# A change to a kernel

A Trainium2 kernel in Tile for eight cores. Each change is traced through the code before it is run; then its result is given, and at the end why.

## The inputs

From the reference program:

~~~python
D_MODEL = 1024
BATCH = 1
SEQ = 1024
DEPTH = 1
CHUNK = 128
SG_HEADS = 8
SG_WIDTH = D_MODEL
SG_HEAD_DIM = SG_WIDTH // SG_HEADS
CV_WIDTH = D_MODEL
CV_K = 31
FFN_DIM = 2816
FFN_K = 3
EPS = 1e-6
IN_COLS = 2 * SG_WIDTH + 2 * CV_WIDTH + 2 * D_MODEL
kernel_name = "hybrid_gmlp_conformer_convffn_encoder"
_drawn_inputs = setup_float32
def setup_float32(seed: int = 0) -> dict:
    key = jax.random.key(0)
    ks = jax.random.split(key, 20)
    f32 = jnp.float32
    L, D = DEPTH, D_MODEL
    def nrm(k, shape, scale):
        return jax.random.normal(k, shape, f32) * scale
    return {
        "x": jax.random.normal(ks[0], (BATCH, SEQ, D), f32),
        "norm1_g": 1.0 + nrm(ks[1], (L, D), 0.02),
        "w_in": nrm(ks[2], (L, D, IN_COLS), D ** -0.5),
        "sg_ln_g": 1.0 + nrm(ks[3], (L, SG_WIDTH), 0.02),
        "sg_ln_b": nrm(ks[4], (L, SG_WIDTH), 0.02),
        "sg_w": nrm(ks[5], (L, SG_HEADS, CHUNK, CHUNK), CHUNK ** -0.5),
        "sg_b": 1.0 + nrm(ks[6], (L, SG_HEADS, CHUNK), 0.1),
        "w_a_out": nrm(ks[7], (L, SG_WIDTH, D), SG_WIDTH ** -0.5),
        "cv_dw_w": nrm(ks[8], (L, CV_K, CV_WIDTH), CV_K ** -0.5),
        "cv_dw_b": nrm(ks[9], (L, CV_WIDTH), 0.02),
        "cv_ln_g": 1.0 + nrm(ks[10], (L, CV_WIDTH), 0.02),
        "cv_ln_b": nrm(ks[11], (L, CV_WIDTH), 0.02),
        "w_b_out": nrm(ks[12], (L, CV_WIDTH, D), CV_WIDTH ** -0.5),
        "w_o": nrm(ks[13], (L, D, D), D ** -0.5),
        "norm2_g": 1.0 + nrm(ks[14], (L, D), 0.02),
        "w_up": nrm(ks[15], (L, D, 2 * FFN_DIM), D ** -0.5),
        "ffn_dw_w": nrm(ks[16], (L, FFN_K, FFN_DIM), FFN_K ** -0.5),
        "ffn_dw_b": nrm(ks[17], (L, FFN_DIM), 0.02),
        "w_down": nrm(ks[18], (L, FFN_DIM, D), FFN_DIM ** -0.5),
        "final_g": 1.0 + nrm(ks[19], (D,), 0.02),
    }
def setup_float32(seed=0):
    import zlib
    import numpy as np
    out = dict(_drawn_inputs(seed))
    spreads = {}
    factors = {'norm1_g': 3.482,
     'sg_ln_g': 8.0,
     'sg_ln_b': 8.0,
     'cv_dw_b': 18.937,
     'cv_ln_g': 62.352,
     'cv_ln_b': 64.0,
     'norm2_g': 12.288,
     'ffn_dw_b': 16.894,
     'final_g': 8.047,
     'sg_b': 3.819}
    for name, (base, spread) in spreads.items():
        noise = np.random.default_rng([zlib.crc32(name.encode()), seed]).standard_normal(out[name].shape)
        drawn = base * np.exp(spread * noise) if base else spread * noise
        out[name] = __import__('jax').numpy.asarray(drawn.astype(out[name].dtype))
    for name, factor in factors.items():
        out[name] = (out[name] * factor).astype(out[name].dtype)
    return out
def setup_inputs():
    return {k: jnp.asarray(v).astype(jnp.bfloat16) for k, v in setup_float32(0).items()}
~~~

## The kernel

This version passes the check below.

~~~python
from contextlib import ExitStack
import concourse.bass as bass
import concourse.tile as tile
from concourse import mybir
from concourse.masks import make_identity
from concourse.replica_groups import get_cc_xor_peer_info
BF = mybir.dt.bfloat16
F32 = mybir.dt.float32
ACT = mybir.ActivationFunctionType
OP = mybir.AluOpType
ALL = ("core_a", "core_b", "hbm")
GROUPS = [list(range(8))]
P = 128
EPS = 1e-6
MB = [128, 128, 96]
def input_shard_spec():
    return {
        "cv_dw_w": (None, None, ALL),
        "cv_dw_b": (None, ALL),
        "ffn_dw_w": (None, None, ALL),
        "ffn_dw_b": (None, ALL),
        "x": (None, ALL, None),
        "w_down": (None, None, ("core_a", "core_b")),
        "final_g": (("core_a", "core_b"),),
    }
def kernel(tc: tile.TileContext, ins: dict, outs: list) -> None:
    nc = tc.nc
    out = outs[0]
    V, A, G, PE, SP = nc.vector, nc.scalar, nc.gpsimd, nc.tensor, nc.sync
    pid = SP.partition_id()
    with ExitStack() as ctx:
        sb = ctx.enter_context(tc.sbuf_pool(name="sb", bufs=1))
        ov = ctx.enter_context(tc.sbuf_pool(name="ov", bufs=1))
        rot = ctx.enter_context(tc.sbuf_pool(name="rot", bufs=2))
        ps = ctx.enter_context(tc.psum_pool(name="ps", bufs=6))
        pst = ctx.enter_context(tc.psum_pool(name="pst", bufs=2))
        ET = mybir.EngineType
        ctx.enter_context(tc.manual_schedule(engines={ET.PE, ET.Activation, ET.DVE, ET.SP, ET.Pool}))
        def after(dma, ins):
            tc.add_manual_dep(
                dma.ins,
                ins.ins.name,
                mybir.DependencyInfo(mybir.DependencyClass.Sync, mybir.DependencyReason.DATA),
                reason="pace",
            )
        def T(shape, dt, name):
            return sb.tile(list(shape), dt, name=name)
        def O(shape, dt, name, kb):
            return ov.tile(list(shape), dt, name=name, offset=int(kb * 1024))
        def MM(shape=(P, 512)):
            return ps.tile(list(shape), F32, tag="mm", name="mm")
        def TP():
            return pst.tile([P, 4, P], BF, tag="tp", name="tp")
        nrecv = T([P, 8, 1024], BF, "nrecv")
        uvrecv = T([P, 8, 256], BF, "uvrecv")
        grecv = T([P, 8, 256], BF, "grecv")
        crecv = T([P, 8, P], BF, "crecv")
        srecv = T([P, 8, 2], F32, "srecv")
        Rb = T([P, 8, P + 1], BF, "Rb")
        arecv = {(b, t): T([P, 8, P], BF, f"arecv{b}{t}") for b in range(3) for t in range(4)}
        res = T([P, 4, 257], F32, "res")
        wa, wb, wo = (T([P, 8, 1024], BF, n) for n in ("wa", "wb", "wo"))
        land = [w[:, :, c : c + 260] for w in (wa, wb) for c in (0, 512)]
        recvs = [t[:] for t in (nrecv, uvrecv, grecv, crecv, srecv, Rb, res, *arecv.values())] + land
        w_in = ins["w_in"]
        xo = T([P, 1024], BF, "xo")
        g1r = T([8, P], BF, "g1r")
        A.dma_start(out=xo[:, 0:512], in_=ins["x"][0, :, 0:512])
        A.dma_start(out=g1r[:], in_=ins["norm1_g"][0].rearrange("(k p) -> k p", p=P))
        SP.dma_start(out=xo[:, 512:1024], in_=ins["x"][0, :, 512:1024])
        win_ag = O([P, 8, 2, P], BF, "win_ag", 0)
        win_uv = O([P, 8, 256], BF, "win_uv", 4)
        win_gg = O([P, 8, 256], BF, "win_gg", 8)
        def wslice(c0, n, k0, k1):
            return w_in[0, k0 * P : k1 * P, bass.ds(pid * n + c0, n)].rearrange("(k p) c -> p k c", p=P)
        def load_ag(k0):
            ds = []
            for gi, c0 in ((1, 3072), (0, 2048)):
                ds.append(SP.dma_start(out=win_ag[:, k0 : k0 + 2, gi, :], in_=wslice(c0, 128, k0, k0 + 2)))
            return ds[0]
        load_ag(0)
        load_ag(2)
        taps = T([32, P], BF, "taps")
        G.memset(taps[:], 0.0)
        warm = T([P, 512], BF, "warm")
        V.memset(warm[:], 0.0)
        wact = T([P, 1], F32, "wact")
        V.memset(wact[:], 0.0)
        A.activation(wact[:], wact[:], ACT.Sqrt)
        ident = T([P, P], BF, "ident")
        make_identity(nc, ident[:])
        mhalf = T([P, 1], F32, "mhalf")
        G.memset(mhalf[:], -0.5)
        epst = T([P, 1], F32, "epst")
        G.memset(epst[:], EPS)
        ones = T([P, P], BF, "ones")
        G.memset(ones[:], 1.0)
        hT = O([P, 1056], BF, "hT", 26.5)
        G.memset(hT[:, 0:15], 0.0)
        G.memset(hT[:, 1039:1056], 0.0)
        def warmup(n, cols=512):
            pm = MM()
            for _ in range(n):
                PE.matmul(pm[:, 0:cols], warm[:, 0:P], warm[:, 0:cols], start=True, stop=True)
        PIECES = [(k, k + 1) for k in range(8)]
        nsems = len(PIECES) + 1 + 5 + 1 + 3 + 5 + 1 + 4
        with tc.collective(replica_groups=GROUPS, shared_outs=recvs, sems=nsems) as cc:
            sems = list(cc.sems)
            def send(dst, src, **kw):
                s = sems.pop()
                n = cc.remote_dma_broadcast_einops(dst, src, remote_sem=s, **kw)
                cc.wait_inc(s, n, acquire=[dst])
            def a2a(dst, src):
                send(dst, src, rearrange="R p S f -> S p R f")
            def ag(dst, src):
                send(dst, src, repeat="R p f -> S p R f")
            def rstd(ssq, n):
                t = rot.tile([P, 1], F32, name="rs_t")
                if n == 2:
                    G.tensor_scalar(t[:], ssq[:, 0:1], ssq[:, 1:2], EPS, OP.add, OP.add)
                else:
                    G.tensor_scalar(t[:], ssq[:, 0:1], EPS, None, OP.add)
                r = rot.tile([P, 1], F32, name="rs_r")
                G.tensor_tensor(r[:], t[:], mhalf[:], OP.pow)
                return r
            def sumsq(src, dst):
                junk = rot.tile([P, 512], BF, name="junk")
                j = junk[:] if len(src.shape) == 2 else junk[:].rearrange("p (q c) -> p q c", q=src.shape[1])
                A.activation(j, src, ACT.Square, scale=1.0 / 32, accum_out=dst)
            nsend = T([P, 8, P], BF, "nsend")
            nfl = nsend[:].rearrange("p a b -> p (a b)")
            def transposes(src, h):
                tp = TP()
                for k in range(4):
                    PE.transpose(tp[:, k, :], src[:, (h * 4 + k) * P : (h * 4 + k + 1) * P], ident[:])
                return tp
            def send_T(src, g, k0, k1):
                tp = TP()
                for k in range(k0, k1):
                    PE.transpose(tp[:, k - k0, :], src[:, k * P : (k + 1) * P], ident[:])
                return send_piece(tp, g, k0, k1)
            def send_piece(tp, g, k0, k1):
                e = V.tensor_tensor(
                    nsend[:, k0:k1, :],
                    tp[:, 0 : k1 - k0, :],
                    g[:, k0:k1].unsqueeze(2).to_broadcast([P, k1 - k0, P]),
                    OP.mult,
                )
                sl = slice(k0 * P, k1 * P)
                ag(nrecv[:, :, sl], nfl[:, sl])
                return e
            def row_of(r):
                dg = rot.tile([P, P], BF, name="dg", bufs=1)
                V.tensor_scalar(dg[:], ident[:], r[:], None, OP.mult)
                rs = rot.tile([P, P + 1], BF, name="rs_row", bufs=1)
                V.tensor_copy(rs[:, P : P + 1], r[:])
                pr = pst.tile([P, P], F32, tag="tp", name="pr")
                PE.matmul(pr[:], ones[:], dg[:], start=True, stop=True)
                rows.append(V.tensor_copy(rs[:, 0:P], pr[:]))
                return rs[:]
            rows = []
            def by4(v):
                return v.rearrange("p (r t) -> p r t", r=4)
            nr = nrecv[:].rearrange("p r (k t) -> p r k t", k=8)
            warmup(4)
            warmup(1, 256)
            pg = pst.tile([P, 8], BF, tag="tp", name="pg")
            PE.transpose(pg[:], g1r[:], ident[0:8, 0:8])
            g1 = T([P, 8], F32, "g1")
            V.tensor_copy(g1[:], pg[:])
            ss1 = T([P, 2], F32, "ss1")
            for i in range(2):
                sumsq(xo[:, i * 512 : (i + 1) * 512], ss1[:, i : i + 1])
            r1 = T([P, 1], F32, "r1")
            for k0, k1 in PIECES:
                e = send_T(xo, g1, k0, k1)
                if k0 < 7:
                    warmup(1, 192)
                if k0 == 2:
                    after(load_ag(4), e)
                if k0 == 5:
                    after(load_ag(6), e)
            A.dma_start(out=taps[0:31, :], in_=ins["cv_dw_w"][0])
            cvb = T([P, 1], BF, "cvb")
            A.dma_start(out=cvb[:], in_=ins["cv_dw_b"].rearrange("o c -> c o"))
            V.tensor_tensor(r1[:], ss1[:, 0:1], ss1[:, 1:2], OP.add)
            A.activation(r1[:], r1[:], ACT.Sqrt, bias=epst[:])
            A.activation(wact[:], mhalf[:], ACT.Gelu_apprx_tanh)
            V.reciprocal(r1[:], r1[:])
            wsc = MM((P, 4, 8))
            for b in range(4):
                for j in range(4):
                    PE.matmul(
                        wsc[32 * j : 32 * j + 32, b, :],
                        taps[:, 32 * b : 32 * b + 32],
                        ident[0:32, 8 * j : 8 * j + 8],
                        start=True,
                        stop=True,
                        tile_position=(0, 32 * j),
                    )
            e4 = T([P, 32], BF, "e4")
            for j in range(4):
                G.tensor_copy(e4[32 * j : 32 * j + 32, :], ident[32 * j : 32 * j + 32, 32 * j : 32 * j + 32])
            warmup(1, 128)
            agmm = []
            acc = {(gi, t): MM() for t in range(2) for gi in (1, 0)}
            for k in range(8):
                for (gi, t), pm in acc.items():
                    m = PE.matmul(
                        pm[:].rearrange("p (r t) -> p r t", r=4),
                        win_ag[:, k, gi, :],
                        nr[:, t * 4 : (t + 1) * 4, k, :],
                        start=(k == 0),
                        stop=(k == 7),
                    )
                    agmm.append(m)
                if k == 1:
                    ag(Rb[:], row_of(r1))
            cw = T([P, 32, 32], BF, "cw")
            V.scalar_tensor_tensor(
                cw[:],
                e4[:].unsqueeze(1).to_broadcast([P, 32, 32]),
                0.5,
                wsc[:].rearrange("p b i -> p (b i)").unsqueeze(2).to_broadcast([P, 32, 32]),
                OP.mult,
                OP.mult,
            )
            for k0 in (0, 4):
                d = SP.dma_start(out=win_uv[:, k0 : k0 + 4, :], in_=wslice(0, 256, k0, k0 + 4))
                if k0 == 0:
                    after(d, rows[-1])
            for k0 in (0, 4):
                d = SP.dma_start(out=win_gg[:, k0 : k0 + 4, :], in_=wslice(4096, 256, k0, k0 + 4))
            sgw = O([P, 8, P], BF, "sgw", 20.5)
            SP.dma_start(out=sgw[:], in_=ins["sg_w"][0].rearrange("h i j -> i h j"))
            def load_rows(w, name):
                v = ins[name][0].rearrange("(r p) c -> p r c", p=P)
                first = None
                for r in range(8):
                    for i in range(2):
                        sl = slice(i * 512, (i + 1) * 512)
                        d = SP.dma_start(out=w[:, r, sl], in_=v[:, r, sl])
                        first = first or d
                return first
            X = O([P, 4, 1032], BF, "X", 12)
            def times_r1(gi, t):
                d = rot.tile([P, 512], BF, name=f"ag{gi}")
                V.tensor_tensor(by4(d[:]), by4(acc[gi, t][:]), Rb[:, 4 * t : 4 * t + 4, 0:P], OP.mult)
                return d
            R1f, R1h = T([P, 8, 1], F32, "R1f"), T([P, 8, 1], F32, "R1h")
            V.tensor_copy(R1f[:], Rb[:, :, P : P + 1])
            V.tensor_scalar(R1h[:], Rb[:, :, P : P + 1], 0.5, None, OP.mult)
            gr = [times_r1(1, 0), times_r1(1, 1)]
            tgs = []
            for t in range(2):
                tgs.append(rot.tile([P, 512], BF, name="tg"))
                A.activation(tgs[t][:], gr[t][:], ACT.Tanh, scale=0.5)
            ar = [times_r1(0, 0), times_r1(0, 1)]
            for t in range(2):
                V.scalar_tensor_tensor(
                    hT[:, 15 + t * 512 : 15 + (t + 1) * 512], tgs[t][:], 1.0, ar[t][:], OP.add, OP.mult
                )
            for j in range(4):
                for b in range(4):
                    (SP if b % 2 else G).dma_start(
                        out=X[32 * j : 32 * j + 32, b, 0:1031],
                        in_=hT[32 * b : 32 * b + 32, 8 * j : 8 * j + 1031],
                    )
            sgb = T([P, 8], BF, "sgb")
            SP.dma_start(out=sgb[:], in_=ins["sg_b"][0].rearrange("h i -> i h"))
            gB, bB = O([P, 1024], BF, "gB", 22.5), O([P, 1024], BF, "bB", 24.5)
            SP.dma_start(out=gB[:], in_=ins["sg_ln_g"].broadcast_to([P, 1024]))
            SP.dma_start(out=bB[:], in_=ins["sg_ln_b"].broadcast_to([P, 1024]))
            cg, cb, g2 = (T([P, 8], BF, n) for n in ("cg", "cb", "g2"))
            for t, n in ((cg, "cv_ln_g"), (cb, "cv_ln_b"), (g2, "norm2_g")):
                SP.dma_start(out=t[:], in_=ins[n][0].rearrange("(k p) -> p k", p=P))
            load_rows(wa, "w_a_out")
            load_rows(wb, "w_b_out")
            load_rows(wo, "w_o")
            wup = T([P, 8, 704], BF, "wup")
            for k0 in range(0, 8, 2):
                for i in range(2):
                    SP.dma_start(
                        out=wup[:, k0 : k0 + 2, i * 352 : (i + 1) * 352],
                        in_=ins["w_up"][0, k0 * P : (k0 + 2) * P, bass.ds(pid * 352 + i * 2816, 352)].rearrange(
                            "(k p) c -> p k c", p=P
                        ),
                    )
            fw, fb = T([P, 3, 3], BF, "fw"), T([P, 3], BF, "fb")
            G.memset(fw[:, 2, :], 0.0)
            G.memset(fb[:, 2:3], 0.0)
            for b in range(3):
                m = MB[b]
                SP.dma_start(out=fw[:m, b, :], in_=ins["ffn_dw_w"][0, :, b * P : b * P + m].rearrange("k c -> c k"))
                SP.dma_start(out=fb[:m, b : b + 1], in_=ins["ffn_dw_b"][:, b * P : b * P + m].rearrange("o c -> c o"))
            fg = T([P, 256], BF, "fg")
            SP.dma_start(out=fg[:], in_=ins["final_g"][:].unsqueeze(0).broadcast_to([P, 256]))
            wd = [T([P, 8, 256], BF, "wd0"), T([P, 8, 256], BF, "wd1"), None]
            wdv = ins["w_down"][0].rearrange("(r f) c -> f r c", r=8)
            def load_wd(b):
                ds = []
                for r in range(0, 8, 4):
                    ds.append(SP.dma_start(out=wd[b][: MB[b], r : r + 4, :], in_=wdv[b * P : b * P + MB[b], r : r + 4, :]))
                if b == 2:
                    for i in range(2):
                        SP.dma_start(
                            out=wd[2][96:128, 3 * i : 3 * i + 3, :],
                            in_=wdv[2 * P : 2 * P + 96, 6 + i, :].rearrange("(j p) d -> p j d", p=32),
                        )
                return ds[0]
            def natural(w, c, mid=None):
                pm = MM((P, 256))
                for k in range(8):
                    if mid and k == 4:
                        mid()
                    PE.matmul(pm[:], nr[:, c, k, :], w[:, k, :], start=(k == 0), stop=(k == 7))
                return pm
            uvsend = O([P, 8, 256], BF, "uvsend", 30.75)
            uv01 = [MM((P, 256)) for _ in range(2)]
            for k0 in (0, 4):
                for c in range(2):
                    for k in range(k0, k0 + 4):
                        PE.matmul(uv01[c][:], nr[:, c, k, :], win_uv[:, k, :], start=(k == 0), stop=(k == 7))
            for c in range(8):
                pm = uv01[c] if c < 2 else natural(win_uv, c)
                A.activation(uvsend[:, c, :], pm[:], ACT.Gelu_apprx_tanh, scale=R1f[:, c, :])
            a2a(uvrecv[:], uvsend[:])
            wsT = O([P, 8, P], BF, "wsT", 28.75)
            for h in range(2):
                tp = TP()
                for k in range(4):
                    PE.transpose(tp[:, k, :], sgw[:, h * 4 + k, :], ident[:])
                V.tensor_copy(wsT[:, h * 4 : h * 4 + 4, :], tp[:])
            csend, csq = T([P, 8, P], BF, "csend"), T([P, 8, P], BF, "csq")
            for t in range(2):
                pc = MM()
                for i in range(8):
                    for b in range(4):
                        PE.matmul(
                            pc[32 * b : 32 * b + 32, :],
                            cw[:, b * 8 + i, :],
                            X[:, b, i + t * 512 : i + t * 512 + 512],
                            start=(i == 0),
                            stop=(i == 7),
                            tile_position=(0, 32 * b),
                        )
                sl = slice(t * 4, t * 4 + 4)
                pv = pc[:].rearrange("p (s t) -> p s t", s=4)
                A.activation(csend[:, sl, :], pv, ACT.Identity, bias=cvb[:, 0:1])
                V.tensor_tensor(csq[:, sl, :], csend[:, sl, :], csend[:, sl, :], OP.mult)
            csem = sems.pop()
            to_all = "R p S f -> S p R f"
            cn_inc = cc.remote_dma_broadcast_einops(crecv[:], csend[:], remote_sem=csem, rearrange=to_all)
            g2f = T([P, 8], F32, "g2f")
            V.tensor_copy(g2f[:], g2[:])
            fwf, fbf = T([P, 3, 3], F32, "fwf"), T([P, 3], F32, "fbf")
            sgbf = T([P, 8], F32, "sgbf")
            V.tensor_copy(sgbf[:], sgb[:])
            cgh, cbh = T([P, 8], F32, "cgh"), T([P, 8], F32, "cbh")
            V.tensor_scalar(cgh[:], cg[:], 0.5, None, OP.mult)
            V.tensor_scalar(cbh[:], cb[:], 0.5, None, OP.mult)
            gsend = O([P, 8, 256], BF, "gsend", 0)
            def gate(c, mid=None):
                A.activation(gsend[:, c, :], natural(win_gg, c, mid)[:], ACT.Tanh, scale=R1h[:, c, :])
            gate(0)
            pstat = MM((P, 8, 2))
            for s in range(8):
                PE.matmul(pstat[:, s, 0:1], csend[:, s, :], ones[:, 0:1], start=True, stop=True)
                PE.matmul(pstat[:, s, 1:2], csq[:, s, :], ones[:, 0:1], start=True, stop=True)
            ssend = T([P, 8, 2], F32, "ssend")
            V.tensor_copy(ssend[:], pstat[:])
            cn_inc += cc.remote_dma_broadcast_einops(srecv[:], ssend[:], remote_sem=csem, rearrange=to_all)
            cc.wait_inc(csem, cn_inc, acquire=[crecv[:], srecv[:]])
            gate(1)
            gate(2)
            gate(3)
            st, mv = T([P, 2, 6], F32, "st"), T([P, 2], F32, "mv")
            vr = uvrecv[:].rearrange("p a b -> p (a b)")
            for i in range(2):
                V.bn_stats(st[:, i, :], vr[:, 1024 + i * 512 : 1536 + i * 512])
            V.bn_aggr(mv[:], st[:])
            rv = rstd(mv[:, 1:2], 1)
            vn = O([P, 1024], BF, "vn", 4)
            V.tensor_scalar(vn[:], vr[:, 1024:2048], mv[:, 0:1], rv[:], OP.subtract, OP.mult)
            V.tensor_tensor(vn[:], vn[:], gB[:], OP.mult)
            V.tensor_tensor(vn[:], vn[:], bB[:], OP.add)
            gate(4)
            gate(5)
            sgu = O([P, 1024], BF, "sgu", 6)
            pmx = []
            for i in range(2):
                pm = MM()
                for j in range(4):
                    h = i * 4 + j
                    PE.matmul(
                        pm[:, j * P : (j + 1) * P], wsT[:, h, :], vn[:, h * P : (h + 1) * P], start=True, stop=True
                    )
                pmx.append(pm)
            tot, sm = T([P, 2], F32, "tot"), T([P, 4], F32, "sm")
            V.tensor_reduce(tot[:], srecv[:].rearrange("p r f -> p f r"), mybir.AxisListType.X, OP.add)
            V.tensor_scalar(sm[:, 0:2], tot[:], 1.0 / 1024, None, OP.mult)
            V.tensor_tensor(sm[:, 2:3], sm[:, 0:1], sm[:, 0:1], OP.mult)
            V.tensor_tensor(sm[:, 3:4], sm[:, 1:2], sm[:, 2:3], OP.subtract)
            V.tensor_scalar(sm[:, 3:4], sm[:, 3:4], 0.0, None, OP.max)
            rc = rstd(sm[:, 3:4], 1)
            for h in range(8):
                if h == 3:
                    dgs = T([P, 2, P], BF, "dgs")
                    V.tensor_scalar(dgs[:, 0, :], ident[:], rc[:], None, OP.mult)
                    V.tensor_scalar(dgs[:, 1, :], dgs[:, 0, :], sm[:, 0:1], None, OP.mult)
                sl = slice(h * P, (h + 1) * P)
                V.scalar_tensor_tensor(
                    sgu[:, sl], pmx[h // 4][:, (h % 4) * P : (h % 4 + 1) * P], sgbf[:, h : h + 1], vr[:, sl], OP.add, OP.mult
                )
            def evac(tp, dst, h, eng=V):
                if eng is A:
                    A.copy(dst[:, h * 4 : h * 4 + 4, :], tp[:])
                else:
                    V.tensor_copy(dst[:, h * 4 : h * 4 + 4, :], tp[:])
            sguT = O([P, 8, P], BF, "sguT", 14)
            gate(6)
            gate(7, lambda: evac(transposes(sgu, 0), sguT, 0, A))
            a2a(grecv[:], gsend[:])
            pb = MM((P, 2, P))
            PE.matmul(pb[:], ones[:], dgs[:], start=True, stop=True)
            rb = T([P, 2, P], BF, "rb")
            V.tensor_copy(rb[:], pb[:])
            wd[2] = O([P, 8, 256], BF, "wd2", 0)
            def gated(pm, r, first, dst):
                V.scalar_tensor_tensor(dst, grecv[:, first + r, :], 1.0, pm, OP.add, OP.mult)
            pya = [MM(), MM()]
            for i, h in ((0, 0), (1, 0), (0, 1), (1, 1)):
                for r in range(h * 4, h * 4 + 4):
                    if i == h == 0 and r == 2:
                        evac(transposes(sgu, 1), sguT, 1, A)
                    PE.matmul(
                        pya[i][:], sguT[:, r, :], wa[:, r, i * 512 : (i + 1) * 512], start=(r == 0), stop=(r == 7)
                    )
            cn, ct, cy = (O([P, 8, P], BF, n, kb) for n, kb in (("cn", 26.5), ("ct", 28.75), ("cy", 30.75)))
            sT = csq
            m1 = O([P, 1024], F32, "m1", 20.5)
            mg = vn
            mT = sguT
            for q in range(2):
                sl = slice(q * 4, q * 4 + 4)
                V.tensor_tensor(cn[:, sl, :], crecv[:, sl, :], rb[:, 0:1, :].to_broadcast([P, 4, P]), OP.mult)
                V.tensor_tensor(cn[:, sl, :], cn[:, sl, :], rb[:, 1:2, :].to_broadcast([P, 4, P]), OP.subtract)
                for r in range(q * 4, q * 4 + 4):
                    A.activation(ct[:, r, :], cn[:, r, :], ACT.Tanh, bias=cbh[:, r : r + 1], scale=cgh[:, r : r + 1])
                    G.tensor_scalar(cy[:, r, :], cn[:, r, :], cgh[:, r : r + 1], cbh[:, r : r + 1], OP.mult, OP.add)
            for q in range(2):
                for r in range(q * 4, q * 4 + 4, 2):
                    V.scalar_tensor_tensor(
                        sT[:, r : r + 2, :], ct[:, r : r + 2, :], 1.0, cy[:, r : r + 2, :], OP.add, OP.mult
                    )
                for r in (2 * q, 2 * q + 1):
                    gated(pya[q][:, (r % 2) * 256 : (r % 2 + 1) * 256], r, 0, m1[:, r * 256 : (r + 1) * 256])
            w2 = wup[:].rearrange("p k (two c) -> p k two c", two=2)
            w2a = O([P, 8, P], BF, "w2a", 32.75)
            G.tensor_copy(w2a[:, :, 0:96], w2[:, :, 0, 256:352])
            G.tensor_copy(w2a[:, :, 96:128], w2[:, :, 1, 320:352])
            pyb = [MM(), MM((P, 256)), MM((P, 256))]
            pho = [MM(), MM()]
            def wb_half():
                for r in range(8):
                    PE.matmul(pyb[0][:], sT[:, r, :], wb[:, r, 0:512], start=(r == 0), stop=(r == 7))
            def wb_quarter(q, r0, r1):
                for r in range(r0, r1):
                    PE.matmul(
                        pyb[q - 1][:],
                        sT[:, r, :],
                        wb[:, r, q * 256 : (q + 1) * 256],
                        start=(r == 0),
                        stop=(r == 7),
                    )
            def wo_mm(i, r0, r1):
                for r in range(r0, r1):
                    PE.matmul(
                        pho[i][:], mT[:, r, :], wo[:, r, i * 512 : (i + 1) * 512], start=(r == 0), stop=(r == 7)
                    )
            def merge(q):
                sl = slice(q * 256, (q + 1) * 256)
                m2 = rot.tile([P, 512], F32, name="f4", bufs=4)
                gated(pyb[0][:, q * 256 : (q + 1) * 256] if q < 2 else pyb[q - 1][:], q, 4, m2[:, 0:256])
                V.tensor_tensor(mg[:, sl], m2[:, 0:256], m1[:, sl], OP.add)
            def turn(q):
                tp = TP()
                for k in range(2):
                    PE.transpose(tp[:, k, :], mg[:, (q * 2 + k) * P : (q * 2 + k + 1) * P], ident[:])
                A.copy(mT[:, q * 2 : q * 2 + 2, :], tp[:, 0:2, :])
            wb_half()
            merge(0)
            merge(1)
            wb_quarter(2, 0, 8)
            turn(0)
            merge(2)
            wb_quarter(3, 0, 4)
            turn(1)
            wb_quarter(3, 4, 8)
            merge(3)
            wo_mm(0, 0, 2)
            turn(2)
            wo_mm(0, 2, 4)
            turn(3)
            wo_mm(0, 4, 8)
            hx = O([P, 4, 257], F32, "hx", 26.5)
            hb = sgu
            ss2 = T([P, 2], F32, "ss2")
            halves = [slice(i * 512, (i + 1) * 512) for i in range(2)]
            def hq(q):
                sl = slice(q * 256, (q + 1) * 256)
                V.scalar_tensor_tensor(
                    hb[:, sl], pho[q // 2][:, (q % 2) * 256 : (q % 2 + 1) * 256], 0.5, xo[:, sl], OP.mult, OP.add
                )
            def hfull(i):
                d = hx[:, 2 * i : 2 * i + 2, 0:256]
                V.scalar_tensor_tensor(
                    d,
                    pho[i][:].rearrange("p (q c) -> p q c", q=2),
                    0.5,
                    xo[:, halves[i]].rearrange("p (q c) -> p q c", q=2),
                    OP.mult,
                    OP.add,
                )
            hq(0)
            hq(1)
            sumsq(hb[:, 0:512], ss2[:, 0:1])
            wo_mm(1, 0, 2)
            send_T(hb, g2f, 0, 1)
            send_T(hb, g2f, 1, 2)
            wo_mm(1, 2, 4)
            send_T(hb, g2f, 2, 4)
            wo_mm(1, 4, 8)
            hq(2)
            hq(3)
            sumsq(hb[:, 512:1024], ss2[:, 1:2])
            send_T(hb, g2f, 4, 6)
            def up(accs, c0, ks):
                for k in ks:
                    for (b, t), pm in accs.items():
                        m = MB[b]
                        PE.matmul(
                            pm[:m].rearrange("p (r t) -> p r t", r=4),
                            wup[:, k, c0 + b * P : c0 + b * P + m],
                            nr[:, t * 4 : (t + 1) * 4, k, :],
                            start=(k == 0),
                            stop=(k == 7),
                        )
            g01 = {(b, t): MM() for b in range(2) for t in range(2)}
            up(g01, 0, range(0, 1))
            send_T(hb, g2f, 6, 8)
            hfull(1)
            hfull(0)
            r2 = rstd(ss2, 2)
            r2k = T([P, 1], F32, "r2k")
            G.tensor_copy(r2k[:], r2[:])
            G.tensor_copy(hx[:, :, 256:257], r2[:].unsqueeze(1).to_broadcast([P, 4, 1]))
            V.tensor_copy(fwf[:], fw[:])
            V.tensor_copy(fbf[:], fb[:])
            gT = [O([P, 1026], BF, f"gT{b}", 34.75 + 2.25 * b) for b in range(3)]
            for b in range(3):
                G.memset(gT[b][:, 0:1], 0.0)
                G.memset(gT[b][:, 1025:1026], 0.0)
            def gate_out(accs):
                for (b, t), pm in accs.items():
                    m = MB[b]
                    sl = slice(t * 512, (t + 1) * 512)
                    V.tensor_tensor(by4(gT[b][:m, 1 + t * 512 : 1 + (t + 1) * 512]), by4(pm[:m]), Rb[:m, 4 * t : 4 * t + 4, 0:P], OP.mult)
            up(g01, 0, range(1, 4))
            ag(Rb[:], row_of(r2k))
            after(load_wd(0), rows[-1])
            load_wd(1)
            load_wd(2)
            rsem = sems.pop()
            for arm in tc.SwitchCoreId([ET.Pool]):
                rank = arm.logical % 8
                ph, f = divmod(rank, 2)
                n = 0
                for x in (2, 4, 6):
                    mate = get_cc_xor_peer_info(arm.logical, x, node_id_4=arm.node_id_4)
                    cc.remote_dma(
                        res[:, ph, :],
                        hx[:, (rank ^ x) // 2, :],
                        remote_sem=rsem,
                        pid=mate.peer_pid,
                        routing_id=mate.peer_routing_id,
                        dma_engine_mask=mate.peer_dma_mask,
                    )
                    n += bin(mate.peer_dma_mask).count("1")
                G.tensor_copy(res[:, ph, :], hx[:, ph, :])
                cc.wait_inc(rsem, n, acquire=[res[:, p, :] for p in range(4) if p != ph])
            up(g01, 0, range(4, 8))
            gate_out(g01)
            asends = {
                (b, t): O([P, 8, P], BF, f"asend{b}{t}", 8 + 2 * (b * 2 + t % 2)) for b in range(3) for t in range(4)
            }
            ge = {(b, t): O([P, 512], BF, f"ge{b}{t}", 20.5 + b * 2 + t) for b in range(3) for t in range(2)}
            acs, pvs = {}, {}
            def tap1(b, t):
                m = MB[b]
                ac = acs[b, t] = rot.tile([P, 512], F32, name="f4", bufs=4)
                A.activation(
                    ac[:m],
                    gT[b][:m, 1 + t * 512 : 513 + t * 512],
                    ACT.Identity,
                    bias=fbf[:m, b : b + 1],
                    scale=fwf[:m, b, 1:2],
                )
            def product(b, t, i):
                m = MB[b]
                o = t * 512 + i
                tmp = rot.tile([P, 512], F32, name="tmp", bufs=2)
                A.activation(tmp[:m], gT[b][:m, o : 512 + o], ACT.Copy, scale=fwf[:m, b, i : i + 1])
                G.tensor_tensor(acs[b, t][:m], acs[b, t][:m], tmp[:m], OP.add)
            def tap(b, t, i):
                m = MB[b]
                o = t * 512 + i
                ac = acs[b, t]
                V.scalar_tensor_tensor(ac[:m], gT[b][:m, o : 512 + o], fwf[:m, b, i : i + 1], ac[:m], OP.mult, OP.add)
            def gelu(b, t):
                A.activation(ge[b, t][: MB[b]], acs[b, t][: MB[b]], ACT.Gelu_apprx_tanh)
            def times_val(b, t, rows, pv):
                sl = slice(t % 2 * 256, t % 2 * 256 + 256)
                V.tensor_tensor(
                    asends[b, t][rows, 0:2, :],
                    ge[b, t // 2][rows, sl].rearrange("p (s t) -> p s t", s=2),
                    pv[:, sl].rearrange("p (s t) -> p s t", s=2),
                    OP.mult,
                )
            def spread(b, t):
                m = MB[b]
                src = asends[b, t][:m, 0:2, :].rearrange("p s t -> p (s t)").unsqueeze(1).to_broadcast([m, 3, 256])
                dst = asends[b, t][:m, 2:8, :].rearrange("p (q s) t -> p q (s t)", q=3)
                if (b, t) in ((1, 1), (0, 3)):
                    A.copy(dst, src)
                else:
                    (G if (b, t) in ((0, 1), (2, 2), (2, 3)) else V).tensor_copy(dst, src)
            def phase(t, order):
                sem, n, ends = sems.pop(), 0, []
                for b in order:
                    third(t) if b == 2 else whole(b, t)
                    dst, src = pair(b, t)
                    n += cc.remote_dma_broadcast_einops(dst, src, remote_sem=sem, rearrange=to_all)
                    ends.append(dst)
                cc.wait_inc(sem, n, acquire=ends)
            def fold(t, copy):
                a = arecv[2, t]
                for r in range(6):
                    c = 32 * (r % 3)
                    copy(a[96:128, r, :], a[c : c + 32, 6 + r // 3, :])
            def pair(b, t):
                return arecv[b, t][: MB[b]], asends[b, t][: MB[b]]
            def values(b, t):
                pvs[b, t] = MM() if (b, t) != (1, 1) else pst.tile([P, 512], F32, tag="tp", name="pv")
                up({(b, t): pvs[b, t]}, 352, range(8))
            pA = [MM(), MM()]
            for t in range(2):
                for k in range(8):
                    PE.matmul(
                        pA[t][:].rearrange("p (r t) -> p r t", r=4),
                        w2a[:, k, :],
                        nr[:, t * 4 : (t + 1) * 4, k, :],
                        start=(k == 0),
                        stop=(k == 7),
                    )
            pB = MM()
            for k in range(8):
                for t in range(2):
                    PE.matmul(
                        pB[64 * t : 64 * t + 64].rearrange("p (r t) -> p r t", r=4),
                        w2[:, k, 1, 256:320],
                        nr[:, t * 4 : (t + 1) * 4, k, :],
                        start=(k == 0),
                        stop=(k == 7),
                        tile_position=(0, 64 * t),
                    )
            values(0, 0)
            values(1, 0)
            values(0, 1)
            values(1, 1)
            def gate2(t):
                sl = slice(t * 512, (t + 1) * 512)
                V.tensor_tensor(by4(gT[2][0:96, 1 + t * 512 : 1 + (t + 1) * 512]), by4(pA[t][0:96]), Rb[0:96, 4 * t : 4 * t + 4, 0:P], OP.mult)
            def third(t):
                times_val(2, t, slice(0, 64), pB[64 * (t // 2) : 64 * (t // 2) + 64])
                times_val(2, t, slice(64, 96), pA[t // 2][96:128])
                spread(2, t)
            def whole(b, t):
                times_val(b, t, slice(0, P), pvs[b, t // 2][:])
                spread(b, t)
            for b in range(2):
                tap1(b, 0)
            for i in (0, 2):
                for b in range(2):
                    tap(b, 0, i)
            tap1(0, 1)
            product(0, 1, 0)
            product(0, 1, 2)
            gate2(0)
            gelu(0, 0)
            gate2(1)
            gelu(1, 0)
            tap1(2, 0)
            tap(2, 0, 0)
            tap(2, 0, 2)
            tap1(2, 1)
            gelu(2, 0)
            tap(2, 1, 0)
            tap1(1, 1)
            product(1, 1, 0)
            product(1, 1, 2)
            phase(0, (2, 0))
            tap(2, 1, 2)
            gelu(0, 1)
            whole(1, 0)
            a2a(*pair(1, 0))
            gelu(2, 1)
            gelu(1, 1)
            fold(0, A.copy)
            phase(1, (2, 0, 1))
            fold(1, A.copy)
            phase(2, (0, 1, 2))
            phase(3, (0, 1, 2))
            cols = [[(0, 256)]] * 3 + [[(0, 128), (128, 256)]]
            def ssv(t):
                n = len(cols[t])
                return land[t][:, :, 256 : 256 + 2 * n].bitcast(F32)
            def down(t, i, between=None):
                c0, c1 = cols[t][i]
                n = c1 - c0
                py = MM((P, 256)) if t else pst.tile([P, 256], F32, tag="tp", name="py")
                for b in range(3):
                    slots = 6 if b == 2 else 8
                    for r in range(slots):
                        PE.matmul(
                            py[:, 0:n],
                            arecv[b, t][:, r, :],
                            wd[b][:, r, c0:c1],
                            start=(b == 0 and r == 0),
                            stop=(b == 2 and r == slots - 1),
                        )
                y = rot.tile([P, 256], F32, name="y")
                V.scalar_tensor_tensor(y[:, 0:n], py[:, 0:n], res[:, t, 256:257], res[:, t, c0:c1], OP.mult, OP.add)
                if between:
                    between()
                junk = rot.tile([P, 512], BF, name="junk")
                A.activation(junk[:, 0:n], y[:, 0:n], ACT.Square, scale=1.0 / 32, accum_out=ssv(t)[:, 0, i : i + 1])
                V.tensor_tensor(land[t][:, 0, c0:c1], y[:, 0:n], fg[:, c0:c1], OP.mult)
            def peers_of(arm):
                rank = arm.logical % 8
                return rank, [
                    get_cc_xor_peer_info(arm.logical - rank + r, r, node_id_4=arm.node_id_4) for r in range(1, 8)
                ]
            def give(arm, t, i, sem):
                rank, peers = peers_of(arm)
                c0, c1 = cols[t][i]
                if c1 == 256:
                    c1 += 2 * len(cols[t])
                if rank:
                    me = peers[rank - 1]
                    cc.remote_dma(
                        land[t][:, rank, c0:c1].bitcast(F32),
                        land[t][:, 0, c0:c1].bitcast(F32),
                        remote_sem=sem,
                        pid=me.peer_pid,
                        routing_id=me.peer_routing_id,
                        dma_engine_mask=me.peer_dma_mask,
                    )
            def take(arm, t):
                rank, peers = peers_of(arm)
                w = 256 + 2 * len(cols[t])
                if not rank:
                    n = sum(bin(p.peer_dma_mask).count("1") for p in peers)
                    cc.wait_inc(fsem[t], len(cols[t]) * n, acquire=[land[t][:, 1:8, 0:w]])
                else:
                    G.memset(land[t][:, 1:8, 256:w], 0.0)
            def rows_of(t, f):
                return land[t][:, :, 0:256].rearrange("p (q f) d -> p f q d", f=2)[:, f]
            def sums(ts):
                s1 = rot.tile([P, 4], F32, name="s1", bufs=3)
                for j, t in enumerate(ts):
                    v = ssv(t).rearrange("p (q f) a -> p f q a", f=2)
                    d = s1[:, 2 * j : 2 * j + 2]
                    if len(cols[t]) == 1:
                        V.tensor_reduce(d, v[:, :, :, 0], mybir.AxisListType.X, OP.add)
                    else:
                        V.tensor_reduce(d, v, mybir.AxisListType.XY, OP.add)
                s1 = s1[:, 0 : 2 * len(ts)]
                A.activation(s1, s1, ACT.Sqrt, bias=epst[:])
                return s1
            def inverse(s1):
                r3 = rot.tile([P, 2], F32, name="r3", bufs=4)
                V.reciprocal(r3[:], s1)
                return r3
            def normalize(t, f, r, eng=V):
                if eng is A:
                    A.activation(rows_of(t, f), rows_of(t, f), ACT.Copy, scale=r)
                else:
                    eng.tensor_scalar(rows_of(t, f), rows_of(t, f), r, None, OP.mult)
            def store(*blocks):
                with tc.If(pid == 0):
                    for t, f in blocks:
                        r0 = (2 * t + f) * P
                        SP.dma_start(out=out[0, r0 : r0 + P, :].rearrange("p (q d) -> p q d", q=4), in_=rows_of(t, f))
            fsem = [sems.pop() for _ in range(4)]
            def exchange(gives, takes=()):
                for arm in tc.SwitchCoreId([ET.Pool]):
                    for t, i in gives:
                        give(arm, t, i, fsem[t])
                    for t in takes:
                        take(arm, t)
            down(0, 0)
            wsq = T([P, 1], F32, "wsq")
            A.activation(wsq[:], mhalf[:], ACT.Sqrt, scale=-1.0)
            down(1, 0)
            exchange([(0, 0), (1, 0)], takes=(0, 1))
            fold(2, V.tensor_copy)
            fold(3, V.tensor_copy)
            root = sums((0,))
            ra = rot.tile([P, 2], F32, name="r3", bufs=4)
            down(2, 0, lambda: V.reciprocal(ra[:], root))
            exchange([(2, 0)], takes=(2, 3))
            normalize(0, 0, ra[:, 0:1])
            root1 = sums((1,))
            normalize(0, 1, ra[:, 1:2])
            store((0, 0), (0, 1))
            rb1 = rot.tile([P, 2], F32, name="r3", bufs=4)
            def first():
                V.reciprocal(rb1[:], root1)
                normalize(1, 0, rb1[:, 0:1])
            down(3, 0, first)
            down(3, 1)
            exchange([(3, 0), (3, 1)])
            root2 = sums((2,))
            normalize(1, 1, rb1[:, 1:2])
            for t in (2, 3):
                r3 = inverse(root2 if t == 2 else sums((3,)))
                normalize(t, 0, r3[:, 0:1])
                normalize(t, 1, r3[:, 1:2])
            store(*[(t, f) for t in (1, 2, 3) for f in range(2)])
~~~

## The check

Each version is built for the chip and then run in the instruction-level simulator with its race detector on. The run must end, and the outputs must be finite and agree with the reference within bounds. A version can fail by a data race, a semaphore race, a deadlock, NaN or inf, wrong values, a read of memory that it has not written, or a refusal by the build. The simulator fills memory that was never written with NaN and refuses most reads of bytes that still belong to an earlier tile. Tile gives a tile its slot at its first write; tiles of one tag take their slots in the order in which the code first writes them, while other ready work may be reordered; a deadlock over slots is found when the kernel is built.

## Change 1, to the kernel above

~~~diff
--- before.py
+++ after.py
@@ -65,9 +65,9 @@
         w_in = ins["w_in"]
         xo = T([P, 1024], BF, "xo")
         g1r = T([8, P], BF, "g1r")
-        A.dma_start(out=xo[:, 0:512], in_=ins["x"][0, :, 0:512])
+        SP.dma_start(out=xo[:, 0:512], in_=ins["x"][0, :, 0:512])
         A.dma_start(out=g1r[:], in_=ins["norm1_g"][0].rearrange("(k p) -> k p", p=P))
-        SP.dma_start(out=xo[:, 512:1024], in_=ins["x"][0, :, 512:1024])
+        A.dma_start(out=xo[:, 512:1024], in_=ins["x"][0, :, 512:1024])
         win_ag = O([P, 8, 2, P], BF, "win_ag", 0)
         win_uv = O([P, 8, 256], BF, "win_uv", 4)
         win_gg = O([P, 8, 256], BF, "win_gg", 8)
@@ -186,6 +186,14 @@
             V.tensor_tensor(r1[:], ss1[:, 0:1], ss1[:, 1:2], OP.add)
             A.activation(r1[:], r1[:], ACT.Sqrt, bias=epst[:])
             A.activation(wact[:], mhalf[:], ACT.Gelu_apprx_tanh)
+            vecs = T([32, P], BF, "vecs")
+            for i, v in enumerate((ins["norm2_g"], ins["cv_ln_g"], ins["cv_ln_b"])):
+                A.dma_start(out=vecs[8 * i : 8 * i + 8, :], in_=v[0].rearrange("(k p) -> k p", p=P))
+            A.dma_start(out=vecs[24:32, :], in_=ins["sg_b"][0])
+            fvec = T([4, 384], BF, "fvec")
+            G.memset(fvec[:, 352:384], 0.0)
+            A.dma_start(out=fvec[0:3, 0:352], in_=ins["ffn_dw_w"][0])
+            A.dma_start(out=fvec[3:4, 0:352], in_=ins["ffn_dw_b"][:, :])
             V.reciprocal(r1[:], r1[:])
             wsc = MM((P, 4, 8))
             for b in range(4):
@@ -266,35 +274,27 @@
                         out=X[32 * j : 32 * j + 32, b, 0:1031],
                         in_=hT[32 * b : 32 * b + 32, 8 * j : 8 * j + 1031],
                     )
-            sgb = T([P, 8], BF, "sgb")
-            SP.dma_start(out=sgb[:], in_=ins["sg_b"][0].rearrange("h i -> i h"))
             gB, bB = O([P, 1024], BF, "gB", 22.5), O([P, 1024], BF, "bB", 24.5)
             SP.dma_start(out=gB[:], in_=ins["sg_ln_g"].broadcast_to([P, 1024]))
             SP.dma_start(out=bB[:], in_=ins["sg_ln_b"].broadcast_to([P, 1024]))
-            cg, cb, g2 = (T([P, 8], BF, n) for n in ("cg", "cb", "g2"))
-            for t, n in ((cg, "cv_ln_g"), (cb, "cv_ln_b"), (g2, "norm2_g")):
-                SP.dma_start(out=t[:], in_=ins[n][0].rearrange("(k p) -> p k", p=P))
             load_rows(wa, "w_a_out")
             load_rows(wb, "w_b_out")
             load_rows(wo, "w_o")
             wup = T([P, 8, 704], BF, "wup")
-            for k0 in range(0, 8, 2):
+            def load_wup(k0):
+                ds = []
                 for i in range(2):
-                    SP.dma_start(
-                        out=wup[:, k0 : k0 + 2, i * 352 : (i + 1) * 352],
-                        in_=ins["w_up"][0, k0 * P : (k0 + 2) * P, bass.ds(pid * 352 + i * 2816, 352)].rearrange(
-                            "(k p) c -> p k c", p=P
-                        ),
-                    )
-            fw, fb = T([P, 3, 3], BF, "fw"), T([P, 3], BF, "fb")
-            G.memset(fw[:, 2, :], 0.0)
-            G.memset(fb[:, 2:3], 0.0)
-            for b in range(3):
-                m = MB[b]
-                SP.dma_start(out=fw[:m, b, :], in_=ins["ffn_dw_w"][0, :, b * P : b * P + m].rearrange("k c -> c k"))
-                SP.dma_start(out=fb[:m, b : b + 1], in_=ins["ffn_dw_b"][:, b * P : b * P + m].rearrange("o c -> c o"))
-            fg = T([P, 256], BF, "fg")
-            SP.dma_start(out=fg[:], in_=ins["final_g"][:].unsqueeze(0).broadcast_to([P, 256]))
+                    ds.append(
+                        SP.dma_start(
+                            out=wup[:, k0 : k0 + 2, i * 352 : (i + 1) * 352],
+                            in_=ins["w_up"][0, k0 * P : (k0 + 2) * P, bass.ds(pid * 352 + i * 2816, 352)].rearrange(
+                                "(k p) c -> p k c", p=P
+                            ),
+                        )
+                    )
+                return ds[0]
+            for k0 in (0, 2, 4):
+                load_wup(k0)
             wd = [T([P, 8, 256], BF, "wd0"), T([P, 8, 256], BF, "wd1"), None]
             wdv = ins["w_down"][0].rearrange("(r f) c -> f r c", r=8)
             def load_wd(b):
@@ -331,6 +331,17 @@
                 for k in range(4):
                     PE.transpose(tp[:, k, :], sgw[:, h * 4 + k, :], ident[:])
                 V.tensor_copy(wsT[:, h * 4 : h * 4 + 4, :], tp[:])
+            pv_ = pst.tile([P, 4, 8], BF, tag="tp", name="pv_")
+            PE.transpose(pv_[:].rearrange("p a b -> p (a b)"), vecs[:], ident[0:32, 0:32])
+            pf = pst.tile([P, 3, 4], BF, tag="tp", name="pf")
+            for b in range(3):
+                PE.transpose(pf[:, b, :], fvec[:, b * P : (b + 1) * P], ident[0:4, 0:4])
+            g2f, cgh, cbh, sgbf = (T([P, 8], F32, n) for n in ("g2f", "cgh", "cbh", "sgbf"))
+            for i, (d, c) in enumerate(((g2f, 1.0), (cgh, 0.5), (cbh, 0.5), (sgbf, 1.0))):
+                V.tensor_scalar(d[:], pv_[:, i, :], c, None, OP.mult)
+            fwf, fbf = T([P, 3, 3], F32, "fwf"), T([P, 3], F32, "fbf")
+            V.tensor_copy(fwf[:], pf[:, :, 0:3])
+            V.tensor_copy(fbf[:], pf[:, :, 3])
             csend, csq = T([P, 8, P], BF, "csend"), T([P, 8, P], BF, "csq")
             for t in range(2):
                 pc = MM()
@@ -351,14 +362,6 @@
             csem = sems.pop()
             to_all = "R p S f -> S p R f"
             cn_inc = cc.remote_dma_broadcast_einops(crecv[:], csend[:], remote_sem=csem, rearrange=to_all)
-            g2f = T([P, 8], F32, "g2f")
-            V.tensor_copy(g2f[:], g2[:])
-            fwf, fbf = T([P, 3, 3], F32, "fwf"), T([P, 3], F32, "fbf")
-            sgbf = T([P, 8], F32, "sgbf")
-            V.tensor_copy(sgbf[:], sgb[:])
-            cgh, cbh = T([P, 8], F32, "cgh"), T([P, 8], F32, "cbh")
-            V.tensor_scalar(cgh[:], cg[:], 0.5, None, OP.mult)
-            V.tensor_scalar(cbh[:], cb[:], 0.5, None, OP.mult)
             gsend = O([P, 8, 256], BF, "gsend", 0)
             def gate(c, mid=None):
                 A.activation(gsend[:, c, :], natural(win_gg, c, mid)[:], ACT.Tanh, scale=R1h[:, c, :])
@@ -457,8 +460,10 @@
                     gated(pya[q][:, (r % 2) * 256 : (r % 2 + 1) * 256], r, 0, m1[:, r * 256 : (r + 1) * 256])
             w2 = wup[:].rearrange("p k (two c) -> p k two c", two=2)
             w2a = O([P, 8, P], BF, "w2a", 32.75)
-            G.tensor_copy(w2a[:, :, 0:96], w2[:, :, 0, 256:352])
-            G.tensor_copy(w2a[:, :, 96:128], w2[:, :, 1, 320:352])
+            def load_w2a(k0, k1):
+                G.tensor_copy(w2a[:, k0:k1, 0:96], w2[:, k0:k1, 0, 256:352])
+                G.tensor_copy(w2a[:, k0:k1, 96:128], w2[:, k0:k1, 1, 320:352])
+            load_w2a(0, 6)
             pyb = [MM(), MM((P, 256)), MM((P, 256))]
             pho = [MM(), MM()]
             def wb_half():
@@ -534,7 +539,7 @@
             hq(2)
             hq(3)
             sumsq(hb[:, 512:1024], ss2[:, 1:2])
-            send_T(hb, g2f, 4, 6)
+            after(load_wup(6), send_T(hb, g2f, 4, 6))
             def up(accs, c0, ks):
                 for k in ks:
                     for (b, t), pm in accs.items():
@@ -555,8 +560,6 @@
             r2k = T([P, 1], F32, "r2k")
             G.tensor_copy(r2k[:], r2[:])
             G.tensor_copy(hx[:, :, 256:257], r2[:].unsqueeze(1).to_broadcast([P, 4, 1]))
-            V.tensor_copy(fwf[:], fw[:])
-            V.tensor_copy(fbf[:], fb[:])
             gT = [O([P, 1026], BF, f"gT{b}", 34.75 + 2.25 * b) for b in range(3)]
             for b in range(3):
                 G.memset(gT[b][:, 0:1], 0.0)
@@ -571,6 +574,8 @@
             after(load_wd(0), rows[-1])
             load_wd(1)
             load_wd(2)
+            fg = T([P, 256], BF, "fg")
+            SP.dma_start(out=fg[:], in_=ins["final_g"][:].unsqueeze(0).broadcast_to([P, 256]))
             rsem = sems.pop()
             for arm in tc.SwitchCoreId([ET.Pool]):
                 rank = arm.logical % 8
@@ -589,6 +594,7 @@
                     n += bin(mate.peer_dma_mask).count("1")
                 G.tensor_copy(res[:, ph, :], hx[:, ph, :])
                 cc.wait_inc(rsem, n, acquire=[res[:, p, :] for p in range(4) if p != ph])
+            load_w2a(6, 8)
             up(g01, 0, range(4, 8))
             gate_out(g01)
             asends = {
~~~

### Trace

**Step 1. Hunks in order.**
- Hunk 1 swaps the issuing queues of the two halves of `xo`.
- Hunk 2 adds `vecs` [32,128] and `fvec` [4,384] in `sb`, six DMAs on the Activation queue and one Pool memset.
- Hunk 3 drops `sgb`, `cg`, `cb`, `g2`, `fw`, `fb` and their strided loads, turns the `wup` loads into `load_wup(k0)` called for 0, 2, 4, and takes `fg` away from there.
- Hunk 4 adds two PSUM tiles of tag `tp` (`pv_`, `pf`), four transposes and six Vector evacuations into `g2f`, `cgh`, `cbh`, `sgbf`, `fwf`, `fbf`.
- Hunk 5 drops the old copies that made those tiles.
- Hunk 6 splits the `w2a` fill by k.
- Hunk 7 issues `load_wup(6)` with a manual dependency.
- Hunk 8 drops the second `fwf`/`fbf` copies.
- Hunk 9 puts `fg` after `load_wd(2)`.
- Hunk 10 calls `load_w2a(6, 8)` after the Pool switch.

**Step 2. The `xo` halves.** Columns 0:512 now come through SP and 512:1024 through Activation. Both are still loaded from matching columns of `ins["x"]`. The first transposes and `sumsq` read `xo` as a tracked tile, so each waits on its own writer whichever queue issued it.

**Step 3. Is every byte of `vecs` written, in the right row?** For i = 0, 1, 2, rows 0:8, 8:16, 16:24 take `norm2_g`, `cv_ln_g`, `cv_ln_b` in the form "k p". Rows 24:32 take `sg_b[0]`, shape [8,128], which `input_shard_spec` does not shard. All 32×128 elements are covered. Starting a DMA destination at partition 8 or 24 is not an engine access; the engine read is the whole tile from partition 0.

**Step 4. Is every byte of `fvec` written?** `ffn_dw_w` and `ffn_dw_b` are sharded eight ways on 2816, so each core sees 352 columns. Rows 0:3 and row 3 fill 0:352, and the memset fills 352:384 on four partitions. The transpose for b = 2 reads 256:384, so its last 32 columns are zeros. The old code likewise had zeros in `fw[96:128, 2, :]`. No NaN enters.

**Step 5. Transposes into PSUM.** `vecs` as [32,128] with `ident[0:32, 0:32]` gives [128,32] in BF, matching the input dtype as a transpose needs. Column 8i+k at partition p holds v_i[128k+p], which is what `g2[p, k]` held. Column 24+h holds `sg_b[h, p]`, the old `sgb[p, h]`. For `pf`, each transpose writes four bf16 at byte 8b, that is 0, 8, 16. The Trainium skill's PSUM page warns that a 2-byte transpose writes pairs as 4-byte words. Here each run has even length and starts on a word, so nothing spills. A transpose also clears the bank's bits, but no accumulation is open in that bank.

**Step 6. Evacuations.** `V.tensor_scalar(d[:], pv_[:, i, :], c, None, OP.mult)` has one PSUM input and an fp32 SBUF output. `pf[:, :, 3]` starts at byte 6. The PSUM page allows a bf16 read at any multiple of two bytes, so this is legal. Shapes are [P,3,3] into `fwf` and [P,3] into `fbf`. The factors 1, 0.5, 0.5, 1 reproduce the old `g2f`, `cgh`, `cbh`, `sgbf`.

**Step 7. Can the two new `tp` tiles jam the two slots?** The `sgw` pair takes both slots. `pv_` waits for the first `wsT` copy and `pf` for the second. Vector issues those copies first, then the four reads of `pv_` and two of `pf`, and none of them waits on a later PE instruction. The next `tp` user is `transposes(sgu, 0)`. PE also waits for the `vecs` DMAs, which Activation issues early, with nothing ahead of them that needs this PE point. No cycle.

**Step 8. Names and first reads.** `g2f` is first used at `send_T(hb, g2f, 0, 1)`, `sgbf` in the `sgu` loop, `cgh` and `cbh` in the `ct` loop, `fwf` and `fbf` in `tap1`. All follow Hunk 4. No remaining line names `sgb`, `cg`, `cb`, `g2`, `fw` or `fb`. The loop names `d`, `c`, `v`, `i`, `b` are rebound before later uses. `pv_` differs from `pv`.

**Step 9. `wup` rows 6 and 7.** Trips 0, 2, 4 write k = 0..5. `load_w2a(0, 6)` reads exactly those. `up(g01, 0, range(0, 1))` and `range(1, 4)` read k = 0..3. `load_wup(6)` writes k = 6, 7 before `load_w2a(6, 8)` and `up(g01, 0, range(4, 8))` in program order. So every reader follows a tracked writer.

**Step 10. Is the dependency of that load backwards?** In `after(load_wup(6), send_T(hb, g2f, 4, 6))` Python evaluates left to right. The two DMAs are traced before the Vector multiply they wait for, whereas `after(load_ag(4), e)` has `e` traced first. Does this close a cycle? SP would hold at the first DMA until the multiply ends. The multiply needs its two transposes, hence `hb`, `g2f`, a `tp` slot and the earlier broadcasts that read `nsend`. None of these comes from SP work after the load: `wo`, `wa` and `wb` loads stand ahead of it on SP. The graph is therefore acyclic. Whether the builder accepts an edge to an instruction traced later is not printed. The edge goes by name and is drawn when the kernel is compiled, so both ends exist then. The second DMA carries no manual edge and needs none, since nothing else touches those bytes beforehand.

**Step 11. The late half of `w2a`.** It occupies 32.75 to 34.75 KiB in `ov`. `cy` ends at 32.75, `gT0` begins at 34.75, and `hx` ends below 30.75, so no tile opens over it between the two fills. Pool reaches `load_w2a(6, 8)` after `cc.wait_inc(rsem, ...)`. That wait needs mates' `hx` sends, which stand earlier in their Pool streams and need neither `w2a` nor `pA`. `pA` is the first reader of `w2a`, written after the call. Closed without a cycle across cores.

**Step 12. `fg` and the SP tail.** `fg` now sits behind `load_wd(2)`, which waits for `wd[2]`'s slot over `gsend`. Its first reader is in `down`, far later. `load_wd(0)` still waits on `rows[-1]`, the second `row_of`, which does not need SP beyond `wup`.

**Step 13. Space.** `sb` gains 256 + 768 bytes per partition and loses under 200. A rough sum of `sb` (about 137 KiB), `ov` (41.3) and `rot` (22.5) is near 201 of about 208 KiB, so one more KiB fits.

**Step 14. Weighing.** No certain fault was found. Riskiest is the late write of `wup[:, 6:8]` together with its forward edge. It is closed on memory by the order `load_wup(6)`, then `load_w2a(6, 8)` and `up(g01, 0, range(4, 8))`, and on deadlock by the absence of any SP product in the multiply's inputs after that load. The remaining doubt is the builder's treatment of the edge, which would show as a deadlock or refusal. The forecast is a pass.

Verdict before the run: it passes the check (chance of passing: 77 in 100).

### Result

The version passed the check.

## Why change 1 passed

A near version read memory that it had not written, or went out of bounds:

~~~text
concourse.bass_interp.WorkerFailure: Worker process crashed during simulation: 2 (exit code 1), 3 (exit code 1), 4 (exit code 1), 5 (exit code 1), 6 (exit code 1), 7 (exit code 1)
Worker 2 raised RuntimeError: Attempt to read data for sbuf tensor wup_427 (id: 66) accessed memory that's partially uninitialized
(The other workers' errors are in this exception's `raised`, and on stderr.)
~~~

From that version to this one:

~~~diff
--- before.py
+++ after.py
@@ -461,6 +461,8 @@
             w2 = wup[:].rearrange("p k (two c) -> p k two c", two=2)
             w2a = O([P, 8, P], BF, "w2a", 32.75)
-            G.tensor_copy(w2a[:, :, 0:96], w2[:, :, 0, 256:352])
-            G.tensor_copy(w2a[:, :, 96:128], w2[:, :, 1, 320:352])
+            def load_w2a(k0, k1):
+                G.tensor_copy(w2a[:, k0:k1, 0:96], w2[:, k0:k1, 0, 256:352])
+                G.tensor_copy(w2a[:, k0:k1, 96:128], w2[:, k0:k1, 1, 320:352])
+            load_w2a(0, 6)
             pyb = [MM(), MM((P, 256)), MM((P, 256))]
             pho = [MM(), MM()]
@@ -593,4 +595,5 @@
                 G.tensor_copy(res[:, ph, :], hx[:, ph, :])
                 cc.wait_inc(rsem, n, acquire=[res[:, p, :] for p in range(4) if p != ph])
+            load_w2a(6, 8)
             up(g01, 0, range(4, 8))
             gate_out(g01)
~~~

It could most easily have broken at `w2a`, which Pool begins to fill from `wup` long before the last two k rows are loaded. `load_wup` runs for k0 = 0, 2, 4 at the top, which writes k = 0..5. `load_wup(6)` is written only beside `send_T(hb, g2f, 4, 6)`, after the first `w2a` fill. `load_w2a(0, 6)` keeps the early fill to rows already written. `load_w2a(6, 8)` copies the rest after `load_wup(6)` in program order, so Tile gives those copies a wait on the DMAs. `pA`, the first reader of `w2a`, comes later still.

The near version differs only there: `G.tensor_copy(w2a[:, :, 0:96], w2[:, :, 0, 256:352])` and its neighbour read all eight k rows at the early place. No earlier writer of k = 6, 7 existed to wait for; the later DMA could only be ordered behind the read. The message, `sbuf tensor wup_427` "partially uninitialized", fits: six rows written, two not. It names the tensor but not the instruction; the two versions differ only in these copies, and every other reader of k = 6, 7 stands after `load_wup(6)`, so these copies are the readers. The deciding rule, from the code and the message: without a manual edge, a reader waits only on a writer traced before it. In the original kernel the loop `for k0 in range(0, 8, 2)` protected the same copies.

On a chip. No chip run of this version is shown, and a pass in the simulator leaves that open.

The trace in hindsight. The forecast was right. Step 9 decided it, by matching the loads 0, 2, 4 to `load_w2a(0, 6)` and `load_wup(6)` to `load_w2a(6, 8)`; step 11 placed `pA` after both fills.

Step 11 is false at "Pool reaches `load_w2a(6, 8)` after `cc.wait_inc(rsem, ...)`" and "That wait needs mates' `hx` sends". The call executes nothing and holds no engine; later accesses of the acquired `res` rows wait for the count, and `load_w2a(6, 8)` touches none. Its conclusion, no cycle, stands.

Step 10 left open whether the builder takes an edge to an instruction traced later; the pass settles that. Step 13's rough space sum recounts to about 201 KiB before the change and about 202 KiB with the added KiB, and is also settled.

Step 1 is false at "the second `fwf`/`fbf` copies": those were the only writes of `fwf` and `fbf`, and for these two tiles Hunk 5 removes only the line that declares them. Nothing in the verdict rests on it.

To carry over. When a load is split and its last part moved later, list every reader of the whole tile and check that each reads only parts whose loads stand before it in program order, copies into repacked tiles such as `w2a` included.
